# A change to a kernel

A Trainium2 kernel in Tile for eight cores. Each change is traced through the code before it is run; then its result is given, and at the end why.

## The inputs

From the reference program:

~~~python
D_MODEL = 1024
BATCH = 1
SEQ = 256
DEPTH = 2
N_MIXERS = 2
N_HEADS = 16
HEAD_DIM = D_MODEL // N_HEADS
MOBA_BLOCK = 256
MOBA_TOPK = 3
Q_CHUNK = 128
POOL_WINDOWS = (2, 4, 8, 16)
N_POOL_GROUPS = len(POOL_WINDOWS)
POOL_GROUP_DIM = D_MODEL // N_POOL_GROUPS
D_FF = ((8 * D_MODEL // 3 + 127) // 128) * 128
N_ATTN_LAYERS = (DEPTH + N_MIXERS - 1) // N_MIXERS
N_POOL_LAYERS = DEPTH // N_MIXERS
EPS = 1e-6
NEG = -1e30
kernel_name = "hybrid_moba_pool_macaron"
_drawn_inputs = setup_float32
def setup_float32(seed: int = 0) -> dict:
    key = jax.random.key(0)
    ks = jax.random.split(key, 11)
    f32 = jnp.float32
    x = jax.random.normal(ks[0], (BATCH, SEQ, D_MODEL), f32)
    ln_gains = 1.0 + 0.02 * jax.random.normal(ks[1], (DEPTH, 3, D_MODEL), f32)
    ffn_w_gate = jax.random.normal(ks[2], (DEPTH, 2, D_MODEL, D_FF), f32) * D_MODEL ** -0.5
    ffn_w_up = jax.random.normal(ks[3], (DEPTH, 2, D_MODEL, D_FF), f32) * D_MODEL ** -0.5
    ffn_w_down = jax.random.normal(ks[4], (DEPTH, 2, D_FF, D_MODEL), f32) * D_FF ** -0.5
    attn_w_qkv = jax.random.normal(ks[5], (N_ATTN_LAYERS, D_MODEL, 3 * D_MODEL), f32) * D_MODEL ** -0.5
    attn_w_o = jax.random.normal(ks[6], (N_ATTN_LAYERS, D_MODEL, D_MODEL), f32) * D_MODEL ** -0.5
    pool_w = jax.random.normal(ks[7], (N_POOL_LAYERS, N_POOL_GROUPS, POOL_GROUP_DIM, POOL_GROUP_DIM), f32) * POOL_GROUP_DIM ** -0.5
    pool_scale = 1.0 + 0.1 * jax.random.normal(ks[8], (N_POOL_LAYERS, D_MODEL), f32)
    final_gain = 1.0 + 0.02 * jax.random.normal(ks[9], (D_MODEL,), f32)
    return {"x": x, "ln_gains": ln_gains, "ffn_w_gate": ffn_w_gate, "ffn_w_up": ffn_w_up,
            "ffn_w_down": ffn_w_down, "attn_w_qkv": attn_w_qkv, "attn_w_o": attn_w_o,
            "pool_w": pool_w, "pool_scale": pool_scale, "final_gain": final_gain}
def setup_float32(seed=0):
    import zlib
    import numpy as np
    out = dict(_drawn_inputs(seed))
    spreads = {}
    factors = {}
    for name, (base, spread) in spreads.items():
        noise = np.random.default_rng([zlib.crc32(name.encode()), seed]).standard_normal(out[name].shape)
        drawn = base * np.exp(spread * noise) if base else spread * noise
        out[name] = __import__('jax').numpy.asarray(drawn.astype(out[name].dtype))
    for name, factor in factors.items():
        out[name] = (out[name] * factor).astype(out[name].dtype)
    return out
def setup_inputs():
    return {k: jnp.asarray(v).astype(jnp.bfloat16) for k, v in setup_float32(0).items()}
~~~

## The kernel

This version passes the check below.

~~~python
import numpy as np
from concourse import mybir
import concourse.bass as bass
AX = ("core_a", "core_b", "hbm")
D, S, DFF, F = 1024, 256, 2816, 352
EPS = 1e-6
BF = mybir.dt.bfloat16
FP = mybir.dt.float32
ACT = mybir.ActivationFunctionType
ALU = mybir.AluOpType
ENG = mybir.EngineType
def input_shard_spec():
    return {
        "ffn_w_gate": (None, None, None, AX),
        "ffn_w_up": (None, None, None, AX),
        "ffn_w_down": (None, None, AX, None),
        "attn_w_o": (None, None, AX),
        "pool_w": (None, ("core_a", "core_b"), None, "hbm"),
        "pool_scale": (None, AX),
        "final_gain": (AX,),
    }
def _alibi_table():
    q = np.arange(128)[:, None]
    k = np.arange(256)[None, :]
    dist = 128 + q - k
    t = np.zeros((8, 128, 2, 256), np.float32)
    for c in range(8):
        for i in range(2):
            slope = np.float32(2.0 ** (-8.0 * (2 * c + i + 1) / 16))
            t[c, :, i, :] = np.where(dist >= 0, -8 * slope * dist.astype(np.float32), np.float32(-8e30))
    return t
def _pool_table(np_bf):
    t = np.arange(128)[:, None]
    tp = np.arange(128)[None, :]
    out = np.zeros((8, 128, 3, 128), np.float32)
    for c in range(8):
        w = (2, 4, 8, 16)[c // 2]
        d = tp - t
        inwin = (d >= 0) & (d < w)
        out[c, :, 0, :] = np.where(inwin, 1.0 / np.minimum(tp + 1, w), 0.0) - (d == 0)
        out[c, :, 1, :] = np.where(inwin, 1.0 / w, 0.0) - (d == 0)
        d2 = d + 128
        out[c, :, 2, :] = np.where((d2 >= 0) & (d2 < w), 1.0 / w, 0.0)
    return out.astype(np_bf)
def kernel(tc, ins, outs):
    nc = tc.nc
    np_bf = mybir.dt.np(BF) if hasattr(mybir.dt, "np") else None
    if np_bf is None:
        import ml_dtypes
        np_bf = ml_dtypes.bfloat16
    ident_np = np.eye(128, dtype=np.float32)
    t_alibi = nc.inline_tensor(_alibi_table(), name="alibi_tab")
    t_pool = nc.inline_tensor(_pool_table(np_bf), name="pool_tab")
    t_idb = nc.inline_tensor(np.concatenate([ident_np, 0.5 * ident_np], 1).astype(np_bf), name="ident_tab")
    t_idf = nc.inline_tensor(ident_np, name="identf_tab")
    out = outs[0]
    with tc.sbuf_pool(name="sb", bufs=1) as sb, tc.psum_pool(name="ps", bufs=1) as ps:
        cnt = [0]
        ROT = dict(snd=3, s=1, pr=2, dgs=2, ptb=2, o=2, sq=2, xg=4, res=4, resg=4, dg=2, rb=4, gs=2, sl=2, s2=2, a=2,
                   ms=4, vb=2, rc=4, ot=2, sf=2, junk=2, ssrow=4)
        def T(shape, dt, nm):
            cnt[0] += 1
            if nm in ROT:
                return sb.tile(shape, dt, name=f"{nm}_{cnt[0]}", tag=nm, bufs=ROT[nm])
            return sb.tile(shape, dt, name=f"{nm}_{cnt[0]}")
        def P(shape, tag, dt=FP, bufs=1):
            cnt[0] += 1
            return ps.tile(shape, dt, name=f"p{tag}_{cnt[0]}", tag=tag, bufs=bufs)
        idb = T([128, 256], BF, "idb")
        idf = T([128, 128], FP, "idf")
        ident, halfid = idb[:, 0:128], idb[:, 128:256]
        onesf = T([128, 128], FP, "onesf")
        onesb = T([128, 1], BF, "onesb")
        mhalf = T([128, 1], FP, "mhalf")
        ones8 = T([8, 128], BF, "ones8")
        ones1 = T([1, 128], BF, "ones1")
        xt = [T([128, 1024], BF, "xt") for _ in range(2)]
        x0 = [T([128, 8, 128], BF, "x0") for _ in range(2)]
        g0row = T([8, 128], BF, "g0row")
        g0 = T([128, 8], FP, "g0")
        sqj = T([128, 1024], BF, "sqj")
        grow = T([6, 128], BF, "grow")
        prow = T([1, 128], BF, "prow")
        wz = T([128, 512], BF, "wz")
        warm = T([128, 1], FP, "warm")
        gfrow = T([1, 128], BF, "gfrow")
        gcol = T([128, 8], FP, "gcol")
        psg = T([128, 1], FP, "psg")
        pscol = T([128, 1], FP, "pscol")
        gfb = T([128, 128], FP, "gfb")
        alibi = T([128, 2, 256], FP, "alibi")
        pmat = T([128, 3, 128], BF, "pmat")
        wg = [T([128, 8, 384], BF, f"wg{f}") for f in range(4)]
        wu = [T([128, 8, 384], BF, f"wu{f}") for f in range(4)]
        wd = [T([128, 3, 1024], BF, f"wd{f}") for f in range(4)]
        wqkv = T([128, 8, 3, 128], BF, "wqkv")
        wo = T([128, 8, 128], BF, "wo")
        wpool = T([128, 2, 128], BF, "wpool")
        RX = [x0] + [[T([128, 8, 128], BF, f"rx{n}") for _ in range(2)] for n in range(1, 6)]
        RS = [None] + [[T([8, 128], BF, f"rs{n}") for _ in range(2)] for n in range(1, 6)]
        RA = [[T([128, 8, 128], BF, f"ra{n}") for _ in range(2)] for n in range(4)]
        RO = [T([128, 8, 128], BF, "ro") for _ in range(2)]
        RF = [T([128, 8, 65], FP, "rf") for _ in range(2)]
        recvs = [t[:] for g in RX[1:] + RS[1:] + RA for t in g] + [t[:] for t in RO + RF]
        nc.vector.memset(wz[:], 0.0)
        nc.vector.memset(mhalf[:], -0.5)
        dma = nc.sync.dma_start
        dma(out=xt[0][:], in_=ins["x"][0, 0:128, :])
        nc.scalar.dma_start(out=idb[:], in_=t_idb[:, :])
        nc.scalar.dma_start(out=g0row[:], in_=ins["ln_gains"][0, 0].rearrange("(k p) -> k p", k=8))
        nc.scalar.activation(out=warm[:], in_=mhalf[:], func=ACT.Silu)
        def ffn_loads(f):
            l, i = f // 2, f % 2
            g = ins["ffn_w_gate"][l, i].rearrange("(k p) f -> p k f", p=128)
            u = ins["ffn_w_up"][l, i].rearrange("(k p) f -> p k f", p=128)
            r = []
            for w, src in ((wg[f], g), (wu[f], u)):
                for q in range(4):
                    r.append((w[:, 2 * q:2 * q + 2, 0:F], src[:, 2 * q:2 * q + 2, :]))
            for kt in range(3):
                n = 128 if kt < 2 else 96
                r.append((wd[f][0:n, kt, :], ins["ffn_w_down"][l, i, kt * 128:kt * 128 + n, :]))
            return r
        lq = ffn_loads(0)
        for d, src in lq[0:4]:
            dma(out=d, in_=src)
        dma(out=xt[1][:], in_=ins["x"][0, 128:256, :])
        for d, src in lq[4:]:
            dma(out=d, in_=src)
        pid = nc.sync.partition_id()
        dma(out=grow[:], in_=ins["ln_gains"][:, :, bass.ds(pid * 128, 128)].rearrange("l i f -> (l i) f"))
        wq_src = ins["attn_w_qkv"][0].rearrange("(k p) f -> p k f", p=128)
        lq = []
        for j in range(3):
            for q in range(2):
                lq.append((wqkv[:, 4 * q:4 * q + 4, j, :], wq_src[:, 4 * q:4 * q + 4, bass.ds(pid * 128 + j * 1024, 128)]))
        lq.append((alibi[:], t_alibi[bass.ds(pid, 1)].rearrange("o p a b -> (o p) a b")))
        wo_src = ins["attn_w_o"][0].rearrange("(k p) f -> p k f", p=128)
        for q in range(2):
            lq.append((wo[:, 4 * q:4 * q + 4, :], wo_src[:, 4 * q:4 * q + 4, :]))
        lq += ffn_loads(1)
        lq.append((prow[:], ins["pool_scale"][:, :]))
        lq += ffn_loads(2)
        lq.append((wpool[:], ins["pool_w"][0, 0].rearrange("(k p) f -> p k f", p=128)))
        lq.append((pmat[:], t_pool[bass.ds(pid, 1)].rearrange("o p a b -> (o p) a b")))
        lq.append((gfrow[:], ins["final_gain"][:].unsqueeze(0)))
        lq += ffn_loads(3)
        sync_dep = mybir.DependencyInfo(mybir.DependencyClass.Sync, mybir.DependencyReason.DATA)
        last_mm = [None]
        for d, src in lq[:4]:
            dma(out=d, in_=src)
        lq = lq[4:]
        def pump(n=1):
            for _ in range(n):
                if lq:
                    d, src = lq.pop(0)
                    li = dma(out=d, in_=src)
                    if last_mm[0] is not None:
                        tc.add_manual_dep(li.ins, last_mm[0].ins.name, sync_dep, reason="paced load")
        nc.vector.memset(onesb[:], 1.0)
        nc.vector.memset(onesf[:], 1.0)
        nc.vector.memset(ones8[:], 1.0)
        nc.vector.memset(ones1[:], 1.0)
        for f in range(4):
            (nc.vector if f == 0 else nc.gpsimd).memset(wg[f][:, :, F:384], 0.0)
            (nc.vector if f == 0 else nc.gpsimd).memset(wu[f][:, :, F:384], 0.0)
        nc.vector.tensor_copy(out=idf[:], in_=ident)
        pid_pe = nc.tensor.partition_id()
        own = nc.tensor.snap(pid_pe * 128)
        grp2 = nc.tensor.snap((pid_pe // 2) * 2)
        groups = [list(range(8))]
        with tc.collective(replica_groups=groups, shared_outs=recvs, sems=36) as cc, \
                tc.manual_schedule(engines={ENG.PE, ENG.Activation, ENG.DVE, ENG.Pool}):
            sem_i = [0]
            def bcast(dst, src, **kw):
                s = cc.sems[sem_i[0]]
                sem_i[0] += 1
                inc = cc.remote_dma_broadcast_einops(dst, src, remote_sem=s, **kw)
                cc.wait_inc(s, inc, acquire=[dst])
            res = [None, None]
            resg = [None, None]
            rcol = [None, None]
            rbc = [None, None]
            sqt = [None, None]
            def square(h):
                sq = T([128, 128], BF, "sq")
                nc.scalar.activation(out=sq[:], in_=res[h][:], func=ACT.Square, scale=1.0 / 32)
                sqt[h] = sq
            def publish(n, h):
                p = P([1, 128], "m", bufs=2)
                nc.tensor.matmul(p[:], lhsT=onesb[:], rhs=sqt[h][:], start=True, stop=True)
                row = T([1, 128], BF, "ssrow")
                nc.vector.tensor_copy(out=row[:], in_=p[:])
                bcast(RS[n][h][:], row[:], repeat="R p f -> S (R p) f")
            def new_x(n, h, p, col, addg):
                xg = T([128, 128], BF, "xg")
                nc.vector.scalar_tensor_tensor(out=xg[:], in0=p, scalar=col, in1=addg, op0=ALU.mult, op1=ALU.add)
                bcast(RX[n][h][:], xg[:], repeat="R p f -> S p R f")
            def prep_resg(n, h):
                rg = T([128, 128], FP, "resg")
                nc.scalar.activation(out=rg[:], in_=res[h][:], func=ACT.Copy, scale=gcol[:, n:n + 1])
                resg[h] = rg
            def start_ss(h):
                ss = T([128, 1], FP, "ms")
                nc.scalar.activation(out=sqj[:], in_=xt[h][:], func=ACT.Square, scale=1.0 / 32, accum_out=ss[:])
                to_rstd(h, ss[:])
            def start_t(h):
                ps = []
                for q, tag in enumerate(("d2", "s", "m", "m")):
                    p = P([128, 2, 128], tag, dt=BF, bufs=2 if tag == "m" else 1)
                    for k in range(2):
                        c = (q * 2 + k) * 128
                        nc.tensor.transpose(p[:, k, :], xt[h][:, c:c + 128], ident)
                    ps.append(p)
                return ps
            def start_e(h, ps, both=False):
                for q, p in enumerate(ps):
                    if both and q >= 2:
                        for k in range(2):
                            nc.scalar.activation(out=x0[h][:, 2 * q + k, :], in_=p[:, k, :], func=ACT.Copy, scale=g0[:, 2 * q + k:2 * q + k + 1])
                    else:
                        nc.vector.tensor_tensor(out=x0[h][:, 2 * q:2 * q + 2, :], in0=p[:], in1=g0[:, 2 * q:2 * q + 2].unsqueeze(2).to_broadcast([128, 2, 128]), op=ALU.mult)
            def start_res(h):
                p = P([128, 128], "m", dt=BF, bufs=2)
                nc.tensor.transpose(p[:], xt[h][:, bass.ds(own, 128)], ident)
                r = T([128, 128], FP, "res")
                nc.vector.tensor_copy(out=r[:], in_=p[:])
                res[h] = r
            def to_rstd(h, src):
                v = T([128, 1], FP, "ms")
                nc.vector.tensor_scalar(out=v[:], in0=src, scalar1=EPS, scalar2=None, op0=ALU.add)
                rc = T([128, 1], FP, "rc")
                nc.gpsimd.tensor_tensor(out=rc[:], in0=v[:], in1=mhalf[:], op=ALU.pow)
                rcol[h] = rc
            def rstd(n, h):
                p = P([128, 1], "m", bufs=2)
                nc.tensor.matmul(p[:], lhsT=RS[n][h][:], rhs=onesb[0:8, :], start=True, stop=True)
                to_rstd(h, p[:])
            def rstd_b(h):
                p = P([128, 128], "m", bufs=2)
                nc.tensor.matmul(p[:], lhsT=rcol[h][:].to_broadcast([128, 128]), rhs=idf[:], start=True, stop=True)
                rb = T([128, 128], FP, "rb")
                nc.scalar.activation(out=rb[:], in_=p[:], func=ACT.Copy)
                rbc[h] = rb
            def ffn_gu(f, n, h, first=False):
                x = RX[n][h]
                G = P([128, 2, 128], "g")
                G2 = P([128, 4, 128], "d0")
                U = P([128, 2, 128], "u")
                U2 = P([128, 4, 128], "d1")
                a = T([128, 3, 128], BF, "a")
                gs = T([128, 3, 128], BF, "gs")
                sl = T([128, 3, 128], BF, "sl")
                s2 = T([128, 3, 128], BF, "s2")
                def mm(dst, w, m):
                    for k in range(8):
                        last_mm[0] = nc.tensor.matmul(dst, lhsT=w[:, k, m * 128:(m + 1) * 128], rhs=x[:, k, :], start=k == 0, stop=k == 7)
                def mm3(d01, d2, w, inner=None):
                    for k in range(8):
                        if inner and k == 4:
                            inner()
                        for m in range(3):
                            last_mm[0] = nc.tensor.matmul(d01[:, m, :] if m < 2 else d2[:, 0, :], lhsT=w[:, k, m * 128:(m + 1) * 128], rhs=x[:, k, :],
                                                          start=k == 0 and m != 1, stop=k == 7, skip_group_check=True)
                rb = lambda lo, hi: rbc[h][:].unsqueeze(1).to_broadcast([128, hi - lo, 128])
                def gate1(src, lo, hi):
                    nc.vector.tensor_tensor(out=gs[:, lo:hi, :], in0=src, in1=rb(lo, hi), op=ALU.mult)
                    nc.scalar.activation(out=sl[:, lo:hi, :], in_=gs[:, lo:hi, :], func=ACT.Silu)
                def gate2(lo, hi):
                    nc.vector.tensor_tensor(out=s2[:, lo:hi, :], in0=sl[:, lo:hi, :], in1=rb(lo, hi), op=ALU.mult)
                def hidden(src, lo, hi):
                    nc.vector.tensor_tensor(out=a[:, lo:hi, :], in0=src, in1=s2[:, lo:hi, :], op=ALU.mult)
                if first:
                    mm3(G, G2, wg[f], lambda: rstd_b(h))
                    gate1(G[:], 0, 2)
                    gate1(G2[:, 0:1, :], 2, 3)
                    gate2(0, 2)
                    gate2(2, 3)
                    yield
                    mm3(U, U2, wu[f])
                    hidden(U[:], 0, 2)
                    hidden(U2[:, 0:1, :], 2, 3)
                    yield a
                    return
                mm(G[:, 0, :], wg[f], 0)
                pump(2)
                yield
                mm(G[:, 1, :], wg[f], 1)
                rstd_b(h)
                gate1(G[:], 0, 2)
                yield
                mm(G2[:, 0, :], wg[f], 2)
                gate1(G2[:, 0:1, :], 2, 3)
                yield
                gate2(0, 2)
                mm(U[:, 0, :], wu[f], 0)
                gate2(2, 3)
                yield
                mm(U[:, 1, :], wu[f], 1)
                pump(3)
                hidden(U[:], 0, 2)
                yield
                mm(U2[:, 0, :], wu[f], 2)
                hidden(U2[:, 0:1, :], 2, 3)
                yield a
            def ffn_down(f, h, a, mid=None):
                snd = T([128, 8, 128], BF, "snd")
                for lo, hi, tag in ((0, 4, "d0"), (4, 6, "d1"), (6, 8, "d2")):
                    d = P([128, 4, 128], tag)
                    for kts in ((0, 1), (2,)) if lo == 0 else ((0, 1, 2),):
                        for j in range(lo, hi):
                            for kt in kts:
                                n = 128 if kt < 2 else 96
                                last_mm[0] = nc.tensor.matmul(d[:, j - lo, :], lhsT=wd[f][0:n, kt, j * 128:(j + 1) * 128], rhs=a[0:n, kt, :],
                                                              start=kt == 0 and j == lo, stop=kt == 2, skip_group_check=True)
                    if lo == 4:
                        nc.vector.tensor_copy(out=snd[:, 4:6, :], in_=d[:, 0:2, :])
                    else:
                        nc.scalar.activation(out=snd[:, lo:hi, :], in_=d[:, 0:hi - lo, :], func=ACT.Copy)
                    if lo == 4 and mid:
                        mid()
                bcast(RA[f][h][:], snd[:], rearrange="R P S F -> S P R F")
            def ffn_sum(f, n, h):
                p = P([128, 128], "s")
                for r in range(8):
                    nc.tensor.matmul(p[:], lhsT=halfid, rhs=RA[f][h][:, r, :], start=r == 0, stop=r == 7)
                new_x(n, h, p[:], gcol[:, n:n + 1], resg[h][:])
                r2 = T([128, 128], FP, "res")
                nc.vector.tensor_tensor(out=r2[:], in0=p[:], in1=res[h][:], op=ALU.add)
                res[h] = r2
                square(h)
            kT = T([128, 256], BF, "kT")
            vv = [T([128, 128], BF, "v") for _ in range(2)]
            qT = [T([128, 128], BF, "qT") for _ in range(2)]
            def attn_qkv(n, h):
                x = RX[n][h]
                pq = P([128, 3, 128], "g")
                def proj(j):
                    for k in range(8):
                        last_mm[0] = nc.tensor.matmul(pq[:, j, :], lhsT=wqkv[:, k, j, :], rhs=x[:, k, :], start=k == 0, stop=k == 7)
                proj(0)
                pump(2 + (1 - h))
                if h:
                    proj(1)
                rstd(n, h)
                if not h:
                    proj(1)
                for k in range(8):
                    last_mm[0] = nc.tensor.matmul(pq[:, 2, :], lhsT=x[:, k, :], rhs=wqkv[:, k, 2, :], start=k == 0, stop=k == 7)
                rstd_b(h)
                nc.vector.tensor_tensor(out=qT[h][:], in0=pq[:, 0, :], in1=rbc[h][:], op=ALU.mult)
                nc.vector.tensor_tensor(out=kT[:, h * 128:(h + 1) * 128], in0=pq[:, 1, :], in1=rbc[h][:], op=ALU.mult)
                nc.scalar.activation(out=vv[h][:], in_=pq[:, 2, :], func=ACT.Copy, scale=rcol[h][:])
            at = [{}, {}]
            def attn_scores(h):
                nk = 128 * (h + 1)
                s = T([128, 2, 256], FP, "s")
                nmx = T([128, 2], FP, "nmx")
                sm = T([128, 2], FP, "sm")
                rr = T([128, 2], FP, "rr")
                pr = T([128, 2, 256], BF, "pr")
                dgs = T([128, 2, 128], BF, "dgs")
                pss = []
                for i in range(2):
                    p = P([128, 256], "d%d" % i)
                    last_mm[0] = nc.tensor.matmul(p[:, 0:nk], lhsT=qT[h][64 * i:64 * i + 64, :], rhs=kT[64 * i:64 * i + 64, 0:nk], start=True, stop=True)
                    pss.append(p)
                for i in range(2):
                    nc.vector.tensor_tensor_reduce(out=s[:, i, 0:nk], in0=pss[i][:, 0:nk], in1=alibi[:, i, 256 - nk:256], scale=-0.125, scalar=3.0e38, op0=ALU.add, op1=ALU.min, accum_out=nmx[:, i:i + 1])
                    nc.scalar.activation(out=pr[:, i, 0:nk], in_=s[:, i, 0:nk], func=ACT.Exp, bias=nmx[:, i:i + 1], scale=-1.0, accum_out=sm[:, i:i + 1])
                for i in range(2):
                    nc.vector.reciprocal(out=rr[:, i:i + 1], in_=sm[:, i:i + 1])
                    nc.vector.tensor_scalar(out=dgs[:, i, :], in0=ident, scalar1=rr[:, i:i + 1], scalar2=None, op0=ALU.mult)
                at[h].update(pr=pr, dgs=dgs)
            def attn_pt(h):
                pr, dgs = at[h]["pr"], at[h]["dgs"]
                ptb = T([128, 4, 128], BF, "ptb")
                for i in range(2):
                    pt = P([128, 4, 128], "ug"[i])
                    for b in range(h + 1):
                        last_mm[0] = nc.tensor.matmul(pt[:, b, :], lhsT=pr[:, i, b * 128:(b + 1) * 128], rhs=dgs[:, i, :], start=True, stop=True)
                    if i:
                        nc.scalar.activation(out=ptb[:, 2 * i:2 * i + h + 1, :], in_=pt[:, 0:h + 1, :], func=ACT.Copy)
                    else:
                        nc.vector.tensor_copy(out=ptb[:, 2 * i:2 * i + h + 1, :], in_=pt[:, 0:h + 1, :])
                at[h].update(ptb=ptb)
            def attn_pv(h):
                ptb = at[h]["ptb"]
                po = P([128, 128], "s")
                for i in range(2):
                    for b in range(h + 1):
                        last_mm[0] = nc.tensor.matmul(po[64 * i:64 * i + 64, :], lhsT=vv[b][:, 64 * i:64 * i + 64], rhs=ptb[:, 2 * i + b, :], start=b == 0, stop=b == h)
                ot = T([128, 128], BF, "ot")
                nc.vector.tensor_copy(out=ot[:], in_=po[:])
                bcast(RO[h][:], ot[:], repeat="R p f -> S p R f")
            def attn_out(n, h):
                p = P([128, 128], "s")
                for k in range(8):
                    nc.tensor.matmul(p[:], lhsT=wo[:, k, :], rhs=RO[h][:, k, :], start=k == 0, stop=k == 7)
                new_x(n, h, p[:], gcol[:, n:n + 1], resg[h][:])
                r2 = T([128, 128], FP, "res")
                nc.vector.tensor_tensor(out=r2[:], in0=p[:], in1=res[h][:], op=ALU.add)
                res[h] = r2
                square(h)
            zz = [T([128, 128], BF, "z") for _ in range(2)]
            def pool_mix(n, h):
                x = RX[n][h]
                p = P([128, 128], "s")
                for k in range(2):
                    nc.tensor.matmul(p[:], lhsT=x[:, bass.ds(grp2 + k, 1), :].rearrange("p o f -> p (o f)"), rhs=wpool[:, k, :], start=k == 0, stop=k == 1)
                nc.scalar.activation(out=zz[h][:], in_=p[:], func=ACT.Copy, scale=rcol[h][:])
                p2 = P([128, 128], "s")
                nc.tensor.matmul(p2[:], lhsT=zz[h][:], rhs=pmat[:, h, :], start=True, stop=h == 0)
                if h:
                    nc.tensor.matmul(p2[:], lhsT=zz[0][:], rhs=pmat[:, 2, :], start=False, stop=True)
                new_x(n + 1, h, p2[:], psg[:], resg[h][:])
                r2 = T([128, 128], FP, "res")
                nc.vector.scalar_tensor_tensor(out=r2[:], in0=p2[:], scalar=pscol[:], in1=res[h][:], op0=ALU.mult, op1=ALU.add)
                res[h] = r2
                square(h)
            def last_down(f, h, a, mid=None):
                snd = T([128, 8, 128], BF, "snd")
                for lo, hi, tag in ((0, 4, "d0"), (4, 6, "d1"), (6, 8, "d2")):
                    d = P([128, 4, 128], tag)
                    for kt in range(3):
                        n = 128 if kt < 2 else 96
                        nc.tensor.matmul(d[:, 0:hi - lo, :].rearrange("p a b -> p (a b)"), lhsT=a[0:n, kt, :], rhs=wd[f][0:n, kt, lo * 128:hi * 128], start=kt == 0, stop=kt == 2)
                    if lo == 4:
                        nc.vector.tensor_copy(out=snd[:, lo:hi, :], in_=d[:, 0:hi - lo, :])
                    else:
                        nc.scalar.activation(out=snd[:, lo:hi, :], in_=d[:, 0:hi - lo, :], func=ACT.Copy)
                    if lo == 0 and mid:
                        mid()
                bcast(RA[f][h][:], snd[:], rearrange="R P S F -> S P R F")
            def last_sum(f, h):
                p = P([128, 128], "s")
                nc.tensor.matmul(p[:], lhsT=res[h][:], rhs=idf[:], start=True, stop=False)
                for r in range(8):
                    nc.tensor.matmul(p[:], lhsT=halfid, rhs=RA[f][h][:, r, :], start=False, stop=r == 7)
                sf = T([128, 65], FP, "sf")
                junk = T([128, 128], BF, "junk")
                nc.vector.tensor_tensor(out=sf[:, 0:64].bitcast(BF), in0=p[:], in1=gfb[:], op=ALU.mult)
                nc.scalar.activation(out=junk[:], in_=p[:], func=ACT.Square, accum_out=sf[:, 64:65])
                bcast(RF[h][:], sf[:], repeat="R p f -> S p R f")
            def last_norm(h):
                ms = T([128, 1], FP, "ms")
                v = T([128, 1], FP, "ms")
                rc = T([128, 1], FP, "rc")
                o = T([128, 1024], BF, "o")
                ss = RF[h][:, :, 64:65].rearrange("p r o -> p (r o)")
                xb = RF[h][:].rearrange("p r f -> p (r f)").bitcast(BF).rearrange("p (r f) -> p r f", r=8)
                nc.vector.tensor_reduce(out=ms[:], in_=ss, axis=mybir.AxisListType.X, op=ALU.add)
                nc.vector.tensor_scalar(out=v[:], in0=ms[:], scalar1=1.0 / D, scalar2=EPS, op0=ALU.mult, op1=ALU.add)
                nc.gpsimd.tensor_tensor(out=rc[:], in0=v[:], in1=mhalf[:], op=ALU.pow)
                ov = o[:].rearrange("p (r f) -> p r f", r=8)
                nc.vector.tensor_scalar(out=ov[:, 0:5], in0=xb[:, 0:5, 0:128], scalar1=rc[:], scalar2=None, op0=ALU.mult)
                nc.scalar.activation(out=ov[:, 5:8], in_=xb[:, 5:8, 0:128], func=ACT.Copy, scale=rc[:])
                dma(out=out[0, h * 128:(h + 1) * 128, :], in_=o[:])
            pw = P([128, 512], "u")
            for _ in range(7):
                nc.tensor.matmul(pw[:], lhsT=wz[:, 0:128], rhs=wz[:], start=True, stop=True)
            pt = P([128, 8], "m", dt=BF, bufs=2)
            nc.tensor.transpose(pt[:], g0row[:], ident[0:8, 0:8])
            nc.vector.tensor_copy(out=g0[:], in_=pt[:])
            start_ss(0)
            start_e(0, start_t(0))
            def gu(f, n, h, at=None, first=False):
                for i, a in enumerate(ffn_gu(f, n, h, first)):
                    if at and i in at:
                        at[i]()
                return a
            def gains():
                start_res(0)
                start_res(1)
                pt = P([128, 8], "m", dt=BF, bufs=2)
                nc.tensor.transpose(pt[:, 0:6], grow[:], ident[0:6, 0:6])
                nc.vector.tensor_copy(out=gcol[:, 0:6], in_=pt[:, 0:6])
                prep_resg(1, 0)
            hold = []
            def second():
                start_ss(1)
                hold.append(start_t(1))
            def warm_act(func):
                nc.scalar.activation(out=warm[:], in_=mhalf[:], func=func)
            a = gu(0, 0, 0, {0: second}, first=True)
            start_e(1, hold[0], both=True)
            ffn_down(0, 0, a)
            a = gu(0, 0, 1, {0: gains, 2: lambda: ffn_sum(0, 1, 0), 4: lambda: (publish(1, 0), prep_resg(1, 1)), 5: lambda: warm_act(ACT.Exp)})
            ffn_down(0, 1, a)
            prep_resg(2, 0)
            attn_qkv(1, 0)
            attn_scores(0)
            ffn_sum(0, 1, 1)
            attn_pt(0)
            attn_pv(0)
            pump(3)
            publish(1, 1)
            prep_resg(2, 1)
            attn_qkv(1, 1)
            attn_out(2, 0)
            attn_scores(1)
            warm_act(ACT.Silu)
            pump(3)
            publish(2, 0)
            prep_resg(3, 0)
            attn_pt(1)
            attn_pv(1)
            rstd(2, 0)
            pump(2)
            a = gu(1, 2, 0, {2: lambda: (attn_out(2, 1), prep_resg(3, 1)), 4: lambda: publish(2, 1)})
            ffn_down(1, 0, a, mid=lambda: rstd(2, 1))
            a = gu(1, 2, 1, {2: lambda: (ffn_sum(1, 3, 0), prep_resg(4, 0)), 4: lambda: publish(3, 0)})
            ffn_down(1, 1, a, mid=lambda: rstd(3, 0))
            a = gu(2, 3, 0, {2: lambda: (ffn_sum(1, 3, 1), prep_resg(4, 1)), 4: lambda: publish(3, 1)})
            ffn_down(2, 0, a, mid=lambda: rstd(3, 1))
            a = gu(2, 3, 1, {2: lambda: (ffn_sum(2, 4, 0), prep_resg(5, 0)), 4: lambda: publish(4, 0)})
            pt = P([128, 2], "m", dt=BF, bufs=2)
            nc.tensor.transpose(pt[:, 0:1], prow[:], ident[0:1, 0:1])
            nc.vector.tensor_copy(out=pscol[:], in_=pt[:, 0:1])
            nc.vector.tensor_tensor(out=psg[:], in0=pscol[:], in1=gcol[:, 5:6], op=ALU.mult)
            ffn_down(2, 1, a, mid=lambda: rstd(4, 0))
            pool_mix(4, 0)
            ffn_sum(2, 4, 1)
            publish(5, 0)
            pg = P([128, 128], "m", bufs=2)
            nc.tensor.matmul(pg[:], lhsT=ones1[:], rhs=gfrow[:], start=True, stop=True)
            nc.scalar.activation(out=gfb[:], in_=pg[:], func=ACT.Copy)
            prep_resg(5, 1)
            publish(4, 1)
            rstd(5, 0)
            a = gu(3, 5, 0, {1: lambda: rstd(4, 1), 3: lambda: pool_mix(4, 1), 4: lambda: publish(5, 1)})
            pump(99)
            last_down(3, 0, a, mid=lambda: rstd(5, 1))
            a = gu(3, 5, 1, {2: lambda: last_sum(3, 0)})
            last_down(3, 1, a)
            last_norm(0)
            last_sum(3, 1)
            last_norm(1)
~~~

## The check

Each version is built for the chip and then run in the instruction-level simulator with its race detector on. The run must end, and the outputs must be finite and agree with the reference within bounds. A version can fail by a data race, a semaphore race, a deadlock, NaN or inf, wrong values, a read of memory that it has not written, or a refusal by the build. The simulator fills memory that was never written with NaN and refuses most reads of bytes that still belong to an earlier tile. Tile gives a tile its slot at its first write; tiles of one tag take their slots in the order in which the code first writes them, while other ready work may be reordered; a deadlock over slots is found when the kernel is built.

## Change 1, to the kernel above

~~~diff
--- before.py
+++ after.py
@@ -245,9 +245,6 @@
             def ffn_gu(f, n, h, first=False):
                 x = RX[n][h]
                 G = P([128, 2, 128], "g")
-                G2 = P([128, 4, 128], "d0")
-                U = P([128, 2, 128], "u")
-                U2 = P([128, 4, 128], "d1")
                 a = T([128, 3, 128], BF, "a")
                 gs = T([128, 3, 128], BF, "gs")
                 sl = T([128, 3, 128], BF, "sl")
@@ -271,6 +268,9 @@
                 def hidden(src, lo, hi):
                     nc.vector.tensor_tensor(out=a[:, lo:hi, :], in0=src, in1=s2[:, lo:hi, :], op=ALU.mult)
                 if first:
+                    G2 = P([128, 4, 128], "d0")
+                    U = P([128, 2, 128], "u")
+                    U2 = P([128, 4, 128], "d1")
                     mm3(G, G2, wg[f], lambda: rstd_b(h))
                     gate1(G[:], 0, 2)
                     gate1(G2[:, 0:1, :], 2, 3)
@@ -289,18 +289,21 @@
                 rstd_b(h)
                 gate1(G[:], 0, 2)
                 yield
+                G2 = P([128, 4, 128], "d0")
                 mm(G2[:, 0, :], wg[f], 2)
                 gate1(G2[:, 0:1, :], 2, 3)
                 yield
                 gate2(0, 2)
+                U = P([128, 2, 128], "u")
                 mm(U[:, 0, :], wu[f], 0)
                 gate2(2, 3)
                 yield
                 mm(U[:, 1, :], wu[f], 1)
-                pump(3)
                 hidden(U[:], 0, 2)
                 yield
+                U2 = P([128, 4, 128], "d1")
                 mm(U2[:, 0, :], wu[f], 2)
+                pump(3)
                 hidden(U2[:, 0:1, :], 2, 3)
                 yield a
             def ffn_down(f, h, a, mid=None):
@@ -332,25 +335,25 @@
             kT = T([128, 256], BF, "kT")
             vv = [T([128, 128], BF, "v") for _ in range(2)]
             qT = [T([128, 128], BF, "qT") for _ in range(2)]
-            def attn_qkv(n, h):
+            def attn_qkv(n, h, before=None, inner=None):
                 x = RX[n][h]
-                pq = P([128, 3, 128], "g")
-                def proj(j):
+                pq, pk, pv = P([128, 128], "g"), P([128, 128], "d2"), P([128, 128], "u")
+                for j, p in enumerate((pq, pk)):
                     for k in range(8):
-                        last_mm[0] = nc.tensor.matmul(pq[:, j, :], lhsT=wqkv[:, k, j, :], rhs=x[:, k, :], start=k == 0, stop=k == 7)
-                proj(0)
-                pump(2 + (1 - h))
-                if h:
-                    proj(1)
-                rstd(n, h)
-                if not h:
-                    proj(1)
+                        last_mm[0] = nc.tensor.matmul(p[:], lhsT=wqkv[:, k, j, :], rhs=x[:, k, :], start=k == 0, stop=k == 7)
+                    if j == 0 and before:
+                        before()
+                if inner:
+                    inner()
+                else:
+                    rstd_b(h)
                 for k in range(8):
-                    last_mm[0] = nc.tensor.matmul(pq[:, 2, :], lhsT=x[:, k, :], rhs=wqkv[:, k, 2, :], start=k == 0, stop=k == 7)
-                rstd_b(h)
-                nc.vector.tensor_tensor(out=qT[h][:], in0=pq[:, 0, :], in1=rbc[h][:], op=ALU.mult)
-                nc.vector.tensor_tensor(out=kT[:, h * 128:(h + 1) * 128], in0=pq[:, 1, :], in1=rbc[h][:], op=ALU.mult)
-                nc.scalar.activation(out=vv[h][:], in_=pq[:, 2, :], func=ACT.Copy, scale=rcol[h][:])
+                    last_mm[0] = nc.tensor.matmul(pv[:], lhsT=x[:, k, :], rhs=wqkv[:, k, 2, :], start=k == 0, stop=k == 7)
+                if inner:
+                    rstd_b(h)
+                nc.vector.tensor_tensor(out=qT[h][:], in0=pq[:], in1=rbc[h][:], op=ALU.mult)
+                nc.vector.tensor_tensor(out=kT[:, h * 128:(h + 1) * 128], in0=pk[:], in1=rbc[h][:], op=ALU.mult)
+                nc.scalar.activation(out=vv[h][:], in_=pv[:], func=ACT.Copy, scale=rcol[h][:])
             at = [{}, {}]
             def attn_scores(h):
                 nk = 128 * (h + 1)
@@ -368,18 +371,20 @@
                 for i in range(2):
                     nc.vector.tensor_tensor_reduce(out=s[:, i, 0:nk], in0=pss[i][:, 0:nk], in1=alibi[:, i, 256 - nk:256], scale=-0.125, scalar=3.0e38, op0=ALU.add, op1=ALU.min, accum_out=nmx[:, i:i + 1])
                     nc.scalar.activation(out=pr[:, i, 0:nk], in_=s[:, i, 0:nk], func=ACT.Exp, bias=nmx[:, i:i + 1], scale=-1.0, accum_out=sm[:, i:i + 1])
+                at[h].update(pr=pr, dgs=dgs, sm=sm, rr=rr)
+            def attn_norm(h):
+                sm, rr, dgs = at[h]["sm"], at[h]["rr"], at[h]["dgs"]
                 for i in range(2):
                     nc.vector.reciprocal(out=rr[:, i:i + 1], in_=sm[:, i:i + 1])
                     nc.vector.tensor_scalar(out=dgs[:, i, :], in0=ident, scalar1=rr[:, i:i + 1], scalar2=None, op0=ALU.mult)
-                at[h].update(pr=pr, dgs=dgs)
             def attn_pt(h):
                 pr, dgs = at[h]["pr"], at[h]["dgs"]
                 ptb = T([128, 4, 128], BF, "ptb")
                 for i in range(2):
-                    pt = P([128, 4, 128], "ug"[i])
+                    pt = P([128, 4, 128], ("ug" if not h else ("d2", "s"))[i])
                     for b in range(h + 1):
                         last_mm[0] = nc.tensor.matmul(pt[:, b, :], lhsT=pr[:, i, b * 128:(b + 1) * 128], rhs=dgs[:, i, :], start=True, stop=True)
-                    if i:
+                    if i and not h:
                         nc.scalar.activation(out=ptb[:, 2 * i:2 * i + h + 1, :], in_=pt[:, 0:h + 1, :], func=ACT.Copy)
                     else:
                         nc.vector.tensor_copy(out=ptb[:, 2 * i:2 * i + h + 1, :], in_=pt[:, 0:h + 1, :])
@@ -486,30 +491,27 @@
             start_e(1, hold[0], both=True)
             ffn_down(0, 0, a)
             a = gu(0, 0, 1, {0: gains, 2: lambda: ffn_sum(0, 1, 0), 4: lambda: (publish(1, 0), prep_resg(1, 1)), 5: lambda: warm_act(ACT.Exp)})
-            ffn_down(0, 1, a)
+            ffn_down(0, 1, a, mid=lambda: rstd(1, 0))
             prep_resg(2, 0)
-            attn_qkv(1, 0)
+            attn_qkv(1, 0, before=lambda: pump(3))
             attn_scores(0)
             ffn_sum(0, 1, 1)
+            attn_norm(0)
             attn_pt(0)
+            publish(1, 1)
             attn_pv(0)
-            pump(3)
-            publish(1, 1)
+            pump(4)
             prep_resg(2, 1)
-            attn_qkv(1, 1)
-            attn_out(2, 0)
+            attn_qkv(1, 1, inner=lambda: (rstd(1, 1), attn_out(2, 0), pump(2)))
             attn_scores(1)
             warm_act(ACT.Silu)
-            pump(3)
             publish(2, 0)
+            attn_norm(1)
             prep_resg(3, 0)
-            attn_pt(1)
-            attn_pv(1)
-            rstd(2, 0)
-            pump(2)
-            a = gu(1, 2, 0, {2: lambda: (attn_out(2, 1), prep_resg(3, 1)), 4: lambda: publish(2, 1)})
-            ffn_down(1, 0, a, mid=lambda: rstd(2, 1))
-            a = gu(1, 2, 1, {2: lambda: (ffn_sum(1, 3, 0), prep_resg(4, 0)), 4: lambda: publish(3, 0)})
+            pump(5)
+            a = gu(1, 2, 0, {0: lambda: (attn_pt(1), rstd(2, 0)), 1: lambda: attn_pv(1), 4: lambda: (attn_out(2, 1), prep_resg(3, 1)), 5: lambda: publish(2, 1)})
+            ffn_down(1, 0, a)
+            a = gu(1, 2, 1, {0: lambda: rstd(2, 1), 2: lambda: (ffn_sum(1, 3, 0), prep_resg(4, 0)), 4: lambda: publish(3, 0)})
             ffn_down(1, 1, a, mid=lambda: rstd(3, 0))
             a = gu(2, 3, 0, {2: lambda: (ffn_sum(1, 3, 1), prep_resg(4, 1)), 4: lambda: publish(3, 1)})
             ffn_down(2, 0, a, mid=lambda: rstd(3, 1))
@@ -519,6 +521,7 @@
             nc.vector.tensor_copy(out=pscol[:], in_=pt[:, 0:1])
             nc.vector.tensor_tensor(out=psg[:], in0=pscol[:], in1=gcol[:, 5:6], op=ALU.mult)
             ffn_down(2, 1, a, mid=lambda: rstd(4, 0))
+            pump(99)
             pool_mix(4, 0)
             ffn_sum(2, 4, 1)
             publish(5, 0)
~~~

### Trace

**Step 1. Hunks in diff order.**
- `ffn_gu` head: the `P(...)` calls for `G2` (d0), `U` (u) and `U2` (d1) leave the head. G stays.
- `first` branch: the three calls reappear before `mm3`.
- Ordinary branch: each call sits before its first matmul, and `pump(3)` moves behind the U2 matmuls.
- `attn_qkv`: the single `pq` [128,3,128] in g becomes `pq` (g), `pk` (d2) and `pv` (u), each [128,128] fp32. `rstd(n, h)` is gone from the body, and hooks `before` and `inner` are added.
- `attn_scores` is split: `attn_norm` writes `rr` and `dgs`. `attn_pt(1)` uses d2 and s, and both of its evacuations go to DVE.
- Main sequence: `rstd`, `publish`, `attn_out`, `attn_pt`, `attn_pv` and the pumps are reordered.
- `pump(99)` is added before `pool_mix(4, 0)`.

**Step 2. Are weights still loaded before they are read?**
The queue holds 6 wqkv, 1 alibi, 2 wo, 11 ffn1, 1 prow, 11 ffn2, wpool, pmat, gfrow and 11 ffn3, which is 46. Four go out at once and 42 remain. Of those, positions 1-2 are wqkv, 3 alibi, 4-5 wo, 6-16 ffn1, 17 prow, 18-28 ffn2, 29 wpool, 30 pmat, 31 gfrow, 32-42 ffn3.
- `gu(0,0,1)`: 2+3 = 5. All of wqkv, alibi and wo are issued before `attn_qkv(1, 0)`.
- `before` pump(3): 8. After `attn_pv(0)` pump(4): 12. `inner` pump(2): 14. `pump(5)`: 19.
- `gu(1,2,0)` with its `ffn_down` needs ffn1 up to 16, and 19 are out. It ends at 24, and `gu(1,2,1)` ends at 29.
- `gu(2,3,0)` with its `ffn_down` needs up to 28, and 29 are out. It ends at 34, and `gu(2,3,1)` ends at 39, so prow, wpool, pmat and gfrow are all out.
- `pump(99)` issues the last 3 before `gu(3,5,0)`.
No weight read precedes its load in the code.

**Step 3. Can a paced load form a cycle?**
Each load depends on `last_mm[0]`, a matmul already traced. With `pump(3)` behind U2, the dependency is the k=7 matmul of U2. The loads it paces in `gu(1,2,0)` are positions 22-24, ffn2 weights first read in `gu(2,3,0)`. `inner`'s pump depends on the last `pk` matmul and issues wu pieces of ffn1, read later. Every edge points backwards in the traced order, so a later matmul never stands in front of its own load.

**Step 4. Is `rcol` valid wherever it is read?**
`attn_qkv(1,0)` has `inner` None, so it calls `rstd_b(0)` and reads `rcol[0]`. Its value must come from RS[1][0]. The line `ffn_down(0, 1, a, mid=lambda: rstd(1, 0))` runs earlier, and `publish(1, 0)` is at index 4 of the preceding gu. For h=1, `inner` calls `rstd(1, 1)` before `rstd_b(1)`, and `publish(1, 1)` now precedes `attn_pv(0)`. Its `sqt[1]` comes from `ffn_sum(0, 1, 1)`, earlier still.

`rstd(2, 0)` moves to index 0 of `gu(1,2,0)`. `rstd_b(h)` follows `mm(G[:, 1, :]...)`, after index 0, and `publish(2, 0)` is before the gu. `rstd(2, 1)` is at index 0 of `gu(1,2,1)`, and `publish(2, 1)` at index 5 of the gu before. Does index 5 exist? The yields number 0 (G0), 1 (G1), 2 (G2), 3 (U0), 4 (U1), 5 (`yield a`). It does, and `a` still holds the yielded tile.

**Step 5. PSUM slots in the attention stretch.**
The banks are g, d0, u, d1, d2, s and two of m, eight as before. PE, ACT, DVE and Pool are in `manual_schedule`, so their code order is queue order. A stuck slot would need a reader placed behind the next writer.
- d2: `ffn_down(0,1)` evacuated by ACT; `pk(0)` read by the kT multiply; `pk(1)` read by kT; `attn_pt(1)` i=0 read by `tensor_copy`; then `ffn_down(1,0)`. Each read is traced before the next first write.
- u: U of `gu(0,0,1)` read by `hidden`; `pv(0)` read into `vv[0]`; `pt(0)`; `pv(1)` read into `vv[1]`; U of `gu(1,2,0)`.
- g: `pq(0)`, `pt(0)` i=1, `pq(1)`, G. Each is evacuated first.
- s: `ffn_sum(0,1,1)`, `po(0)` read into `ot`, `attn_out(2,0)` in `inner` read by `new_x` and `r2`, `pt(1)` i=1, `po(1)`, `attn_out(2,1)` at index 4, `ffn_sum(1,3,0)`.
- d0/d1: `attn_scores(1)` is read by DVE, then G2 and U2 write at their new places, then `ffn_down`.
By this order of reads and first writes, no writer waits for a reader traced after it.

**Step 6. Engine cycle inside `gu(1,2,0)`?**
PE order: G0, pt(1) matmuls, rstd matmul, G1, rstd_b, pv(1), G2, U0, U1, attn_out, U2, publish matmul. DVE order: two ptb copies, the EPS add, gate1's multiply, the `ot` copy. The gate1 multiply needs rb, which comes from ACT, from PE's rstd_b, from Pool's pow, from the EPS add ahead of it. PE's pv needs the ptb copies, also ahead. No loop closes. In `attn_qkv(1,1)`, DVE does the EPS add, `new_x`, `r2`, then qT. PE's `attn_out` waits for RO[0], sent after `attn_pv(0)`, so that is also acyclic.

**Step 7. Residual and gain tiles.**
`new_x(2, 0...)` needs `resg[0]` with gain 2. `prep_resg(2, 0)` is before `attn_qkv(1,0)`, and `prep_resg(3, 0)` only after `attn_qkv(1,1)`. For h=1, `prep_resg(2, 1)` precedes `attn_out(2,1)`, and `prep_resg(3, 1)` sits behind it in the same lambda. `ffn_sum(1,3,0)` and `ffn_sum(1,3,1)` then see gain 3. `sq` has two slots: attn_out(2,0)'s square reuses the one published by `publish(1, 0)`, attn_out(2,1)'s the one of `publish(1, 1)`, and the next two follow `publish(2,0)` and `publish(2,1)`.

**Step 8. Accumulation bits and values.**
The Trainium skill's PSUM page says a `first_mm` clears a whole bank's bits per quadrant but no data. `pq`, `pk` and `pv` now have a bank each, and each is one complete group. `attn_pt(1)` writes two closed groups per bank, neither of which accumulates again. In `po`, rows 0-63 and 64-127 are different quadrants. ptb slots 0,1 and 2,3 match `2 * i + b` for h=1.

Does the softmax split lose a name? `at[h].update(pr=pr, dgs=dgs, sm=sm, rr=rr)` precedes `attn_norm(h)`, which precedes each `attn_pt(h)`. The `at` parameter of `gu` is local to `gu`, while `attn_norm` and `attn_pt` close over the outer list. `dgs` is written before pt reads it.

**Step 9. Operands and broadcasts.**
DVE copying PSUM fp32 to SBUF bf16 is an allowed read. The multiplies take one PSUM input each. The broadcast count stays at 10 RX, 10 RS, 8 RA, 2 RO and 2 RF, 32 under 36 sems, and each destination is written once. All cores trace the same order, so semaphore indices agree. The body of `wait_inc` is not printed. Every reader of a received tile is traced after its `bcast`.

**Step 10. Weighing.**
No fault was met. The riskiest new access is `attn_pt(1)` taking d2 and s inside `gu(1,2,0)`, followed by `attn_pv(1)` in s. It is closed by the `tensor_copy` into ptb, traced at index 0, ahead of pv at index 1. Next is `rstd_b(0)` in `attn_qkv(1,0)`, closed by the new `mid`. The forecast is that the version passes.

Verdict before the run: it passes the check (chance of passing: 90 in 100).

### Result

The version passed the check.

## Why change 1 passed

A near version deadlocked:

~~~text
concourse.bass_interp.DeadlockException: Deadlock detected!
Tile pg_199_744 (needed by I-745, InstMatmult from kernel.py::383) is waiting for a slot of tag 'g' of pool 'ps' (bufs=1); all of that tag's slots are held by pg_189_721.
If the tiles on a line above must be live at the same time, raise bufs= for their tag or give some of them another tag.
Core 0, ins I-746, InstMatmult from kernel.py::383 deadlocked waiting for instruction I-745, InstMatmult from kernel.py::383 to start in instruction I-746
Core 0, ins I-747, InstTensorCopy from kernel.py::387 deadlocked waiting for instruction I-746, InstMatmult from kernel.py::383 to complete in instruction I-747
[cut]
~~~

From that version to this one (the hunks that bear on the fault; 7 others are left out):

~~~diff
--- before.py
+++ after.py
@@ -379,5 +382,5 @@
                 ptb = T([128, 4, 128], BF, "ptb")
                 for i in range(2):
-                    pt = P([128, 4, 128], "ug"[i])
+                    pt = P([128, 4, 128], ("ug" if not h else ("d2", "s"))[i])
                     for b in range(h + 1):
                         last_mm[0] = nc.tensor.matmul(pt[:, b, :], lhsT=pr[:, i, b * 128:(b + 1) * 128], rhs=dgs[:, i, :], start=True, stop=True)
~~~

The tightest place is `attn_pt(1)`, now called at index 0 of `gu(1, 2, 0)`. By then `mm(G[:, 0, :], wg[f], 0)` has given G the only slot of tag g. The slot comes free only after `mm(G[:, 1, :], wg[f], 1)` and the `gate1` read, both traced after that hook. PE is in `manual_schedule`, so its code order stands.

The near version still took `"ug"[i]`, so the i=1 tile of `attn_pt(1)` asked for g while G held it. The message names this: `pg_199_744`, needed by I-745, waits for the slot held by `pg_189_721`. I-746 waits for I-745, and the copy I-747 waits for I-746. G's second half stood behind the blocked matmul, so the slot could never be released.

`("ug" if not h else ("d2", "s"))[i]` gives the tile s. Its previous owner, from `attn_out(2, 0)`, was fully read by `new_x` and the `r2` add before the gu. d2 was last read by the kT multiply. In the original kernel `"ug"[i]` was safe for h=1 because `attn_pt(1)` ran before `gu(1, 2, 0)`.

The rule, that a first write waits until the tag's slot is free, comes from the stated slot rule and the message.

On a chip. No chip run of this version is shown, and a pass in the simulator leaves that open.

The trace in hindsight. The forecast was right. Steps 5 and 6 decided it: tag by tag, each read is traced before the next first write, and PE meets G0, the `attn_pt(1)` matmuls, then G1, with those matmuls outside g. Step 3 is false where it says `inner`'s pump "issues wu pieces of ffn1": positions 13 and 14 are the last wu piece and the first wd piece. Both are still issued before `gu(1, 2, 0)`, so the conclusion stands. The other counts recompute: 46 loads, of which four go out at once; of the other 42, 19 are issued before that gu and 39 before `pump(99)`; 32 broadcasts. Step 9 noted the unprinted body of `wait_inc`; the later reads of its `acquire=` buffers wait for the count. The result settles the slot doubts for the build and simulator only.

To carry over. When a call is moved into a hook between two writes of one PSUM tile under a fixed engine order, list the tags that are held at that hook and check that the moved code first writes none of those with `bufs=1`.
